# A change to a kernel

A Trainium2 kernel in Tile. Each change is traced through the code before it is run; then its result is given, and at the end why.

## The inputs

From the reference program:

~~~python
D_MODEL = 1024
BATCH = 1
SEQ = 512
DEPTH = 1
HEAD_DIM = 64
DIL_GROUPS = ((128, 1), (512, 4), (2048, 16))
DIL_HEADS = 4
DIL_WIDTH = len(DIL_GROUPS) * DIL_HEADS * HEAD_DIM
DIL_OUT = DIL_HEADS * HEAD_DIM
SWA_Q_HEADS = 16
SWA_KV_HEADS = 2
SWA_REP = SWA_Q_HEADS // SWA_KV_HEADS
SWA_WINDOW = 128
SWA_Q_WIDTH = SWA_Q_HEADS * HEAD_DIM
SWA_KV_WIDTH = SWA_KV_HEADS * HEAD_DIM
N_ALIBI_HEADS = SWA_Q_HEADS + len(DIL_GROUPS) * DIL_HEADS
ATTN_BLOCK = 128
SPLIT_SIZES = (DIL_WIDTH, DIL_WIDTH, DIL_WIDTH, SWA_Q_WIDTH, SWA_KV_WIDTH, SWA_KV_WIDTH, D_MODEL, D_MODEL)
SPLIT_POINTS = tuple(sum(SPLIT_SIZES[:i + 1]) for i in range(len(SPLIT_SIZES) - 1))
IN_COLS = sum(SPLIT_SIZES)
N_EXPERTS = 32
TOP_K = 4
D_FF = 1024
SWIGLU_LIMIT = 7.0
SWIGLU_ALPHA = 1.702
MOE_BLOCK = 128
LN_EPS = 1e-5
DEEPNORM_ALPHA = (2 * DEPTH) ** 0.25
DEEPNORM_BETA = (8 * DEPTH) ** -0.25
NEG_INF = -1e30
kernel_name = "hybrid_dilated_swa_sink_moe_deepnorm"
def setup_inputs(seed: int = 0) -> dict:
    key = jax.random.key(seed)
    ks = jax.random.split(key, 20)
    f32 = jnp.float32
    beta = DEEPNORM_BETA
    col_scale = jnp.concatenate([
        jnp.ones((2 * DIL_WIDTH,), f32), jnp.full((DIL_WIDTH,), beta, f32),
        jnp.ones((SWA_Q_WIDTH + SWA_KV_WIDTH,), f32), jnp.full((SWA_KV_WIDTH,), beta, f32),
        jnp.ones((2 * D_MODEL,), f32)])
    nrm = lambda k, shape: jax.random.normal(k, shape, f32)
    return {
        "x": nrm(ks[0], (BATCH, SEQ, D_MODEL)),
        "w_in": nrm(ks[1], (DEPTH, D_MODEL, IN_COLS)) * (D_MODEL ** -0.5) * col_scale,
        "sinks": 0.5 * nrm(ks[2], (DEPTH, SWA_Q_HEADS)),
        "w_proj_a": nrm(ks[3], (DEPTH, DIL_OUT, D_MODEL)) * (DIL_OUT ** -0.5),
        "w_proj_b": nrm(ks[4], (DEPTH, SWA_Q_WIDTH, D_MODEL)) * (SWA_Q_WIDTH ** -0.5),
        "w_out": nrm(ks[5], (DEPTH, D_MODEL, D_MODEL)) * (D_MODEL ** -0.5) * beta,
        "ln1_g": 1.0 + 0.05 * nrm(ks[6], (DEPTH, D_MODEL)),
        "ln1_b": 0.02 * nrm(ks[7], (DEPTH, D_MODEL)),
        "router_w": nrm(ks[8], (DEPTH, D_MODEL, N_EXPERTS)) * (D_MODEL ** -0.5),
        "router_b": 0.01 * nrm(ks[9], (DEPTH, N_EXPERTS)),
        "w_gate": nrm(ks[10], (DEPTH, N_EXPERTS, D_MODEL, D_FF)) * (D_MODEL ** -0.5),
        "b_gate": 0.02 * nrm(ks[11], (DEPTH, N_EXPERTS, D_FF)),
        "w_up": nrm(ks[12], (DEPTH, N_EXPERTS, D_MODEL, D_FF)) * (D_MODEL ** -0.5),
        "b_up": 0.02 * nrm(ks[13], (DEPTH, N_EXPERTS, D_FF)),
        "w_down": nrm(ks[14], (DEPTH, N_EXPERTS, D_FF, D_MODEL)) * (D_FF ** -0.5) * beta,
        "b_down": 0.02 * nrm(ks[15], (DEPTH, N_EXPERTS, D_MODEL)),
        "ln2_g": 1.0 + 0.05 * nrm(ks[16], (DEPTH, D_MODEL)),
        "ln2_b": 0.02 * nrm(ks[17], (DEPTH, D_MODEL)),
    }
def setup_inputs(seed=0):
    import zlib
    import numpy as np
    out = dict(_drawn_inputs(seed))
    spreads = {}
    factors = {'sinks': 5.587,
     'router_b': 2.882,
     'b_gate': 8.0,
     'b_up': 8.0,
     'b_down': 6.411,
     'ln2_b': 2.881}
    for name, (base, spread) in spreads.items():
        noise = np.random.default_rng([zlib.crc32(name.encode()), seed]).standard_normal(out[name].shape)
        drawn = base * np.exp(spread * noise) if base else spread * noise
        out[name] = __import__('jax').numpy.asarray(drawn.astype(out[name].dtype))
    for name, factor in factors.items():
        out[name] = (out[name] * factor).astype(out[name].dtype)
    return out
~~~

## The kernel

This version passes the check below. Parts that the changes do not touch are left out, as marked.

~~~python
from contextlib import nullcontext
import numpy as np
import concourse.bass as bass
import concourse.tile as tile
from concourse import mybir
F32 = mybir.dt.float32
F32R = mybir.dt.float32r
BF16 = mybir.dt.bfloat16
U32 = mybir.dt.uint32
I32 = mybir.dt.int32
AF = mybir.ActivationFunctionType
ALU = mybir.AluOpType
AX = mybir.AxisListType
PSUM = bass.MemoryType.PSUM
DRAM = bass.MemoryType.DRAM
P = 128
S = 512
D = 1024
KT = D // P
NE = 32
FIXED, BIG = 2, 18
R, R_SMALL = 96, 64
NT = S // P
NB_MAX = -(-(S - R_SMALL) // R)
W = 2048
ALPHA = 2.0 ** 0.25
EPS = 1e-5
FAR = 1e34
def _turns():
    big, small = list(range(FIXED, BIG)), list(range(BIG, NE))
    turns = list(range(FIXED)) + small[:2]
    middle, end = small[2:-3], small[-3:]
    for i, r in enumerate(big):
        turns += middle[i * len(middle) // len(big):(i + 1) * len(middle) // len(big)] + [r]
    return turns + end
TURNS = _turns()
SLOPES = [float(np.exp2(np.float32(-8.0) * np.float32(h) / np.float32(28))) for h in range(1, 29)]
C_ID, C_IOTA, C_COL, C_TOK = 0, 128, 256, 264
C_DST, C_GO = 272, 276
C_W = 280
M_DIL, M_SWA, M_D4, M_D16 = 0, 384, 768, 896
M_W = 1024
def decoder_kernel(tc, d):
    nc = tc.nc
    V, A, G, T = nc.vector, nc.scalar, nc.gpsimd, nc.tensor
    def mm(out, lhsT, rhs, start, stop, pos=None):
        if pos is None:
            T.matmul(out, lhsT, rhs, start=start, stop=stop)
        else:
            T.matmul(out, lhsT, rhs, start=start, stop=stop, tile_position=pos)
    cst = tc.alloc_tile_pool(name="cst", bufs=1, side="left")
    C = cst.tile([P, C_W], F32, name="C")
    ident = C[:, C_ID:C_ID + P]
    ring_a = tc.alloc_tile_pool(name="ring_a", bufs=4, side="left")
    spl = tc.alloc_tile_pool(name="spl", bufs=3, side="left")
    rt = tc.alloc_tile_pool(name="rt", bufs=1, side="left")
    last = {"load": None}
    def load_chunk(src, n, name):
        t = ring_a.tile([P, W], F32, name=name, tag="w")
        nc.sync.dma_start(t[:, :n], src[:, :n])
        return t
    turns = []
    def load_chunks(src, c0, n, name, ordered=True):
        out = []
        while len(out) < n:
            left = n - len(out)
            turn = turns.pop(next(i for i, (_, size) in enumerate(turns) if size <= left))
            turns.append(turn)
            pool, size = turn
            c = c0 + len(out)
            t = pool.tile([P, size * W], F32, name=f"{name}{c}", tag="w" if size == 1 else "v")
            with tc.issue_after(last["load"].ins) if ordered and last["load"] else nullcontext():
                last["load"] = nc.sync.dma_start(t, src[:, c * W:(c + size) * W])
            out += [[t[:, (2 * i + h) * 1024:(2 * i + h + 1) * 1024] for h in range(2)] for i in range(size)]
        return out
    def free_tiles(n):
        found = []
        while len(found) < n:
            pool, size = turn = turns.pop(0)
            turns.append(turn)
            t = pool.tile([P, size * W], F32, name=f"free{len(found)}", tag="w" if size == 1 else "v")
            found += [t[:, i * W:(i + 1) * W] for i in range(size)]
        return found[:n]
    def split_tiles(name):
        t = spl.tile([P, W], F32, name="w" + name, tag="w").bitcast(F32R)
        return t[:, :1024], t[:, 1024:]
    def split(src, n, name):
        wh, wl = split_tiles(name)
        A.copy(wh[:, :n], src)
        V.tensor_tensor(wl[:, :n], src, wh[:, :n], op=ALU.subtract)
        return wh, wl
    psA = tc.alloc_tile_pool(name="psA", bufs=2, space=PSUM)
    psS = tc.alloc_tile_pool(name="psS", bufs=2, space=PSUM)
    psT = tc.alloc_tile_pool(name="psT", bufs=2, space=PSUM)
    psO = tc.alloc_tile_pool(name="psO", bufs=2, space=PSUM)
    p_out = tc.alloc_tile_pool(name="p_out", bufs=1, side="right")
    p_x = tc.alloc_tile_pool(name="p_x", bufs=1, side="right")
    p_att = tc.alloc_tile_pool(name="p_att", bufs=1, side="right")
    warm = p_att.tile([P, S], BF16, name="warm")
    V.memset(warm, 0.0)
    A.copy(warm[:1, :8], warm[:1, :8])
    ps = psO.tile([P, S], F32, name="ps_warm", tag="o")
    for n in range(8):
        mm(ps, warm[:, :P], warm, True, True)
    oT_h = [p_out.tile([P, S], F32R, name=f"oTh{c}") for c in range(10)]
    oT_l = [p_out.tile([P, S], F32R, name=f"oTl{c}") for c in range(10)]
    xh = [p_x.tile([P, 2, S], F32R, name=f"xh{k}") for k in range(4)]
    xl = [p_x.tile([P, 2, S], F32R, name=f"xl{k}") for k in range(4)]
    def xs(part, k):
        return (xh if part == 0 else xl)[k // 2][:, k % 2, :]
    COMBOS = ((0, 0), (1, 0), (0, 1))
    def proj_tile(halves, col, ps):
        n = 0
        for hf in range(2):
            for kk in range(4):
                k = hf * 4 + kk
                for xp, wp in COMBOS:
                    w = halves[hf][wp].rearrange("p (k c) -> p k c", k=4)[:, kk, col * P:(col + 1) * P]
                    mm(ps, w, xs(xp, k), n == 0, n == 23)
                    n += 1
    def w_in_chunk(i):
        ch = load_chunk(d["w_in"][i], 2048, f"win{i}")
        return [split(ch[:, hf * 1024:(hf + 1) * 1024], 1024, f"in{i}_{hf}") for hf in range(2)]
    def first_chunk():
        ch = ring_a.tile([P, 2048], F32, name="win0", tag="w")
        halves = [split_tiles(f"in0_{hf}") for hf in range(2)]
        x_in = [ring_a.tile([P, 2048], F32, name=f"x{c}", tag="w") for c in range(2)]
        for k in range(0, KT, 2):
            x3 = x_in[k // 4][:, k % 4 * S:(k % 4 + 2) * S].rearrange("p (k s) -> p k s", k=2)
            ws = slice(k * 256, (k + 2) * 256)
            hs = slice(k % 4 * 256, (k % 4 + 2) * 256)
            nc.sync.dma_start(ch[:, ws], d["w_in"][0][:, ws])
            nc.sync.dma_start(x3, d["xT"][k // 2].rearrange("p (k s) -> p k s", k=2))
            wh, wl = halves[k // 4]
            A.copy(wh[:, hs], ch[:, ws])
            V.tensor_tensor(wl[:, hs], ch[:, ws], wh[:, hs], op=ALU.subtract)
            A.copy(xh[k // 2], x3)
            V.tensor_tensor(xl[k // 2], x3, xh[k // 2], op=ALU.subtract)
        return halves
    def qk_tile(halves, col, scale, name):
        ps = psA.tile([P, S], F32, name="ps" + name, tag="acc")
        proj_tile(halves, col, ps)
        t = p_att.tile([P, S], F32, name=name, tag="qk", bufs=10)
        A.mul(t, ps, scale)
        return t
    def tok_ap(row, g, j):
        if g == 0:
            return row[:, j * P:(j + 1) * P]
        return row.rearrange("p (i r) -> p r i", r=4)[:, j, :]
    vdil = [p_att.tile([P, NT, 256], F32, name=f"vd{g}") for g in range(3)]
    def turned_values(vT, g, out):
        ps = psT.tile([P, S], F32, name=f"vps{vT.name}", tag="t")
        for t in range(NT):
            T.transpose(ps[:, t * P:(t + 1) * P], tok_ap(vT, g, t), ident)
        A.copy(out, ps.rearrange("p (t c) -> p t c", t=NT))
    def dil_values(g):
        halves = w_in_chunk(3 + g)
        for c in range(2):
            turned_values(qk_tile(halves, c, 1.0, f"vT{g}{c}"), g, vdil[g][:, :, c * P:(c + 1) * P])
    DBLK = [(0, j, kb) for j in range(NT) for kb in (j - 1, j) if kb >= 0]
    DBLK += [(1, j, j) for j in range(NT)] + [(2, j, j) for j in range(NT)]
    def pcol(g, j, kb):
        if g == 0:
            return j * 256 + (kb - j + 1) * 128
        return 1024 + (g - 1) * 512 + j * 128
    def evac_out(ps, c):
        A.copy(oT_h[c], ps)
        V.tensor_tensor(oT_l[c], ps, oT_h[c], op=ALU.subtract)
    def dil_pair(p, qk):
        st = [p_att.tile([P, NT, 4], F32, name=f"dst{p}{g}", tag=f"dst{g}", bufs=2) for g in range(3)]
        probs = [p_att.tile([P, 2048], F32, name=f"pd{p}_{hh}", tag="probs", bufs=2) for hh in range(2)]
        for g in range(3):
            q, k = qk[g]
            for js in (((0, 1), (2, 3)) if g == 0 else ((0, 1, 2, 3),)):
                banks = [psS.tile([P, S], F32, name=f"sd{p}{hh}{g}{js[0]}", tag="s") for hh in range(2)]
                for n, j in enumerate(js):
                    for hh in range(2):
                        hs = slice(64 * hh, 64 * hh + 64)
                        if g == 0:
                            lo = max(j - 1, 0) * P
                            w = (j + 1) * P - lo
                            c0 = n * 256 + 256 - w
                            mm(banks[hh][:, c0:c0 + w], q[hs, j * P:(j + 1) * P], k[hs, lo:lo + w], True, True,
                               (64 * hh, 0))
                        else:
                            mm(banks[hh][:, j * P:(j + 1) * P], tok_ap(q[hs, :], g, j), tok_ap(k[hs, :], g, j), True,
                               True, (64 * hh, 0))
                for hh in range(2):
                    sl = SLOPES[16 + 4 * g + 2 * p + hh]
                    ps, pr = banks[hh], probs[hh]
                    if g == 0 and js[0] == 0:
                        V.scalar_tensor_tensor(pr[:, 128:512], masks[:, M_DIL:M_DIL + 384], sl,
                                               ps[:, 128:512], op0=ALU.mult, op1=ALU.add)
                        V.tensor_reduce(st[0][:, 0, hh:hh + 1], pr[:, 128:256], axis=AX.X, op=ALU.max, negate=True)
                        V.tensor_reduce(st[0][:, 1, hh:hh + 1], pr[:, 256:512], axis=AX.X, op=ALU.max, negate=True)
                    elif g == 0:
                        dst = pr[:, 512:1024].rearrange("p (b k) -> p b k", b=2)
                        V.scalar_tensor_tensor(
                            dst, masks[:, None, M_DIL + 128:M_DIL + 384].broadcast_to([P, 2, 256]), sl,
                            ps.rearrange("p (b k) -> p b k", b=2), op0=ALU.mult, op1=ALU.add)
                        V.tensor_reduce(st[0][:, 2:4, hh], dst, axis=AX.X, op=ALU.max, negate=True)
                    else:
                        m0 = M_D4 if g == 1 else M_D16
                        c0 = 1024 + (g - 1) * 512
                        dst = pr[:, c0:c0 + 512].rearrange("p (b k) -> p b k", b=4)
                        V.scalar_tensor_tensor(
                            dst, masks[:, None, m0:m0 + P].broadcast_to([P, 4, P]), sl,
                            ps.rearrange("p (b k) -> p b k", b=4), op0=ALU.mult, op1=ALU.add)
                        V.tensor_reduce(st[g][:, :, hh], dst, axis=AX.X, op=ALU.max, negate=True)
                    for j in js:
                        kb0 = max(j - 1, 0) if g == 0 else j
                        c0, c1 = pcol(g, j, kb0), pcol(g, j, j) + P
                        A.activation(pr[:, c0:c1], pr[:, c0:c1], AF.Exp, bias=st[g][:, j, hh:hh + 1],
                                     accum_out=st[g][:, j, 2 + hh:3 + hh])
        def reordered(src, n, to_dilated, name):
            ps = psO.tile([P, S], F32, name=f"rr{name}{p}", tag="o")
            for j in range(NT):
                T.transpose(tok_ap(ps[:n, :], 0 if to_dilated else 1, j), src[:, j, :], ident)
            row = p_att.tile([4, S], F32, name=f"row{name}{p}", tag="row")
            V.tensor_copy(row[:n], ps[:n, :])
            ps = psO.tile([P, S], F32, name=f"rc{name}{p}", tag="o")
            for j in range(NT):
                T.transpose(ps[:, j * n:(j + 1) * n], tok_ap(row[:n, :], 1 if to_dilated else 0, j), ident[:n, :n])
            return ps
        s0 = reordered(st[0], 4, True, "s")
        st0 = p_att.tile([P, NT, 4], F32, name=f"st0{p}", tag="st0")
        V.tensor_copy(st0, s0[:, :16].rearrange("p (j c) -> p j c", j=NT))
        sts = [st0, st[1], st[2]]
        z = p_att.tile([P, NT, 2], F32, name=f"z{p}", tag="z")
        tmp = p_att.tile([P, NT, 2], F32, name=f"ztmp{p}", tag="ztmp")
        fw = [p_att.tile([P, NT, 2], F32, name=f"fw{p}{g}", tag=f"fw{g}") for g in range(3)]
# ... lines 232 to 245 left out
        po = psO.tile([P, S], F32, name=f"po{p}", tag="o")
# ... lines 247 to 254 left out
        def values(b0, blks, turned):
            for n, (g, j, kb) in enumerate(blks):
                for hh in range(2):
                    mm(tok_ap(po[64 * hh:64 * hh + 64, :], g, j),
                       vdil[g][:, kb, (2 * p + hh) * 64:(2 * p + hh) * 64 + 64],
                       turned[hh][:, n * P:(n + 1) * P], b0 + n == 0, b0 + n == 14, (0, 64 * hh))
        for b0 in range(0, 15, 4):
            blks = DBLK[b0:b0 + 4]
            turned = []
            for hh in range(2):
                pt = psT.tile([P, S], F32, name=f"ptp{p}{hh}{b0}", tag="t")
# ... lines 266 to 268 left out
                pts = p_att.tile([P, S], F32, name=f"pts{p}{hh}{b0}", tag="pts", bufs=4)
                A.copy(pts[:, :len(blks) * P], pt[:, :len(blks) * P])
                turned.append(pts)
            todo.append((b0, blks, turned))
            if len(todo) > 1:
                values(*todo.pop(0))
        values(*todo[0])
        evac_out(po, p)
    def dil_qk(p, base):
        qk = []
        for g in range(3):
            halves = w_in_chunk(base + g) if base + g else first_chunk()
            qk.append((qk_tile(halves, 0, 0.125, f"q{p}{g}"), qk_tile(halves, 1, 1.0, f"k{p}{g}")))
        return qk
    qk0 = dil_qk(0, 0)
    masks = p_att.tile([P, M_W], F32, name="masks")
    nc.sync.dma_start(masks, d["masks"])
    nc.sync.dma_start(C, d["consts"])
    sink_bc = p_att.tile([P, 16], F32, name="sink_bc")
    nc.sync.dma_start(sink_bc, d["sinks"].partition_broadcast(P))
    nsink = p_att.tile([P, 16], F32, name="nsink")
# ... lines 290 to 298 left out
    vswa = p_att.tile([P, NT, P], F32, name="vswa")
    turned_values(vT, 0, vswa)
    def swa_probs(i, q):
        nm = p_att.tile([P, 2, NT], F32, name=f"snm{i}", tag="snm", bufs=2)
        den = p_att.tile([P, 2, NT], F32, name=f"sden{i}", tag="sden", bufs=2)
        es = p_att.tile([P, 2, NT], F32, name=f"ses{i}", tag="ses", bufs=2)
        pr = p_att.tile([P, 2048], F32, name=f"pb{i}", tag="probs", bufs=2)
        pr4 = pr.rearrange("p (h j k) -> p h j k", h=2, j=NT)
        for js in ((0, 1), (2, 3)):
            banks = [psS.tile([P, S], F32, name=f"ss{i}{js[0]}{hh}", tag="s") for hh in range(2)]
# ... lines 309 to 340 left out
    def swa_values(i, pr4, den):
        po = psO.tile([P, S], F32, name=f"pob{i}", tag="o")
        turned = []
        def values(j):
            kbs = [j] if j == 0 else [j - 1, j]
            for n, kb in enumerate(kbs):
                for hh in range(2):
                    c0 = (hh * len(kbs) + n) * P
                    mm(po[64 * hh:64 * hh + 64, j * P:(j + 1) * P], vswa[:, kb, 64 * hh:64 * hh + 64],
                       turned[j][:, c0:c0 + P], kb == kbs[0], kb == j, (0, 64 * hh))
        for j in range(NT):
# ... lines 352 to 356 left out
            pt = psT.tile([P, S], F32, name=f"ptb{i}{j}", tag="t")
# ... lines 358 to 363 left out
            pts = p_att.tile([P, S], F32, name=f"ptsb{i}{j}", tag="pts", bufs=4)
            A.copy(pts[:, :n * P], pt[:, :n * P])
            turned.append(pts)
            if j >= 2:
                values(j - 2)
# ... lines 369 to 382 left out
    ring_b = tc.alloc_tile_pool(name="ring_b", bufs=1, side="left")
    ring_m = tc.alloc_tile_pool(name="ring_m", bufs=2, side="left")
    merged = [ring_m.tile([P, 8, S], F32R, name=f"merged{c}", tag="v") for c in range(2)]
    mh = [merged[c // 4][:, c % 4, :] for c in range(KT)]
    ml = [merged[c // 4][:, 4 + c % 4, :] for c in range(KT)]
    p_gate = tc.alloc_tile_pool(name="p_gate", bufs=2, side="left")
    bh = rt.tile([96, 3072], BF16, name="bh")
    for c in range(6):
        cs = slice(c * 512, (c + 1) * 512)
        bt = p_gate.tile([96, 512], F32, name=f"bt{c}", tag="bt", bufs=1)
# ... lines 393 to 400 left out
    for dt in range(KT):
        halves = w_in_chunk(14 + dt)
        sg = []
        for n in range(2):
            ps = psA.tile([P, S], F32, name=f"psg{dt}{n}", tag="acc")
            proj_tile(halves, n, ps)
            s = p_gate.tile([P, S], F32, name=f"sg{dt}{n}", tag=f"sg{n}")
            A.activation(s, ps, AF.Sigmoid)
            sg.append(s)
        ch = load_chunk(d["w_proj"][dt], 1280, f"wpj{dt}")
        parts = [split(ch[:, hf * 640:(hf + 1) * 640], 640, f"pj{dt}_{hf}") for hf in range(2)]
        for n, cs in enumerate((range(0, 2), range(2, 10))):
            ps = psS.tile([P, S], F32, name=f"psp{dt}{n}", tag="s")
# ... lines 414 to 425 left out
    ring_c = tc.alloc_tile_pool(name="ring_c", bufs=1, side="right")
    ring_e = tc.alloc_tile_pool(name="ring_e", bufs=2, side="right")
    dpool = tc.alloc_tile_pool(name="dp", bufs=1, space=DRAM)
    y_dram = dpool.tile([S + P, D], F32, name="y_dram")
    acc_dram = dpool.tile([S + P, D], F32, name="acc_dram")
    mo1 = tc.alloc_tile_pool(name="mo1", bufs=1, side="right")
    p_y = tc.alloc_tile_pool(name="p_y", bufs=1, side="right")
    p_ln = tc.alloc_tile_pool(name="p_ln", bufs=1, side="left")
    g1 = p_ln.tile([P, D], F32, name="g1")
    b1 = p_ln.tile([P, D], F32, name="b1")
    rw = p_ln.tile([P, KT, NE], F32, name="rw")
    rb = p_ln.tile([P, NE], F32, name="rb")
    yT_tiles = [[mo1.tile([P, 4, P], F32, name=f"yTb{n}{h}", tag=("xg0", "ys0")[h], bufs=2) for h in range(2)]
                for n in range(2)]
    r_tiles = [p_y.tile([P, D], F32, name=f"r{t}") for t in range(NT)]
# ... lines 441 to 446 left out
    ubf = p_ln.tile([P, P], BF16, name="ubf")
    V.tensor_scalar(ubf, C[:, C_IOTA:C_IOTA + P], C[:, C_COL:C_COL + 1], None, op0=ALU.is_gt)
    obf = p_ln.tile([P, P], BF16, name="obf")
    G.memset(obf, 1.0)
    maskb = p_ln.tile([P, NT, NE], BF16, name="maskb")
    pos1 = rt.tile([P, NT, NE], F32, name="pos1")
    cnt = rt.tile([P, NE], F32, name="cnt")
    gat = rt.tile([P, NT, NE], F32, name="gat")
    known = rt.tile([P, NT, 2], BF16, name="known")
    G.tensor_copy(known[:, :, 0], C[:, C_TOK:C_TOK + NT])
    G.memset(known[:, :, 1], 1.0)
    def norm_stats(r, sums, sq, eps, pool, name):
        nmu = pool.tile([P, 1], F32, name="nmu" + name, tag="nmu", bufs=2)
        rs = pool.tile([P, 1], F32, name="rs" + name, tag="rs", bufs=2)
        V.tensor_scalar(nmu, sums[:, 0:1], sums[:, 1:2], -1.0 / D, op0=ALU.add, op1=ALU.mult)
        A.activation(sq, r, AF.Square, bias=nmu, accum_out=rs)
        A.activation(rs, rs, AF.Sqrt, bias=eps, scale=1.0 / D)
        V.reciprocal(rs, rs)
        return nmu, rs
    for pool in (psO, psT, psS, psA):
        pool.release()
    psM = tc.alloc_tile_pool(name="psM", bufs=1, space=PSUM, reuse_waits="tile")
    psA = tc.alloc_tile_pool(name="psA2", bufs=2, space=PSUM, reuse_waits="tile")
    psT = tc.alloc_tile_pool(name="psT2", bufs=2, space=PSUM, reuse_waits="tile")
    banks = [(psT, "t"), (psT, "t"), (psA, "acc"), (psA, "acc"), (psM, "m0"), (psM, "m1"), (psM, "m2"), (psM, "m3")]
    mix = [[banks[2 * t + n][0].tile([P, S], F32, name=f"mx{t}{n}", tag=banks[2 * t + n][1]) for n in range(2)]
           for t in range(NT)]
    def mix_step(t, k, w, ns=(0, 1)):
        for xp, wp in COMBOS:
            for n in ns:
                mm(mix[t][n], (mh if xp == 0 else ml)[k][:, t * P:(t + 1) * P], w[wp][:, n * 512:(n + 1) * 512],
                   k == 0 and (xp, wp) == (0, 0), k == KT - 1 and (xp, wp) == (0, 1))
    def norm_tile(t):
        y = r_tiles[t]
        yT = yT_tiles[t % 2]
        sums = p_ln.tile([P, 2], F32, name=f"sums{t}", tag="sums", bufs=2)
# ... lines 483 to 500 left out
        for n in range(2):
            pt = psT.tile([P, S], F32, name=f"yTp{t}{n}", tag="t")
# ... lines 503 to 506 left out
    def small(shape, name, tp, dt=F32, pool=rt):
        return pool.tile([P] + shape, dt, name=f"{name}{tp}", tag=name, bufs=2 if pool is rt else 1)
    def scratch(name, n):
        return mo.tile([P, S], F32, name=name, tag="t0h")[:, :n]
    def choose(oh, if8):
        V.tensor_tensor(oh, C[:, None, None, C_IOTA:C_IOTA + NE].broadcast_to([P, 2, 4, NE]),
                        if8[:, :, 0:4, None].broadcast_to([P, 2, 4, NE]), op=ALU.is_equal)
    def logits(pl, t, yT):
        for k in range(KT):
            mm(pl[:, t % 2 * NE:(t % 2 + 1) * NE], yT[k // 4][:, k % 4, :], rw[:, k, :], k == 0, k == KT - 1)
    def route_places(tp, pl):
# ... lines 518 to 531 left out
        pp = psA.tile([P, S], F32, name=f"pp{tp}", tag="acc")
# ... lines 533 to 552 left out
    def info_of(name, weight, pool):
        info = pool.tile([P, NT, 5], BF16, name=f"info{name}", tag="info", bufs=2)
        rest = pool.tile([P, NT], F32, name=f"rest{name}", tag="rest", bufs=2)
        V.tensor_copy(info[:, :, :2], known)
        src = weight
        for n in range(3):
            V.tensor_copy(info[:, :, 2 + n], src)
            if n < 2:
                V.tensor_tensor(rest, src, info[:, :, 2 + n], op=ALU.subtract)
                src = rest
        return info
    def w_out_splits(c):
        ch = load_chunk(d["w_out"][c], 2048, f"wo{c}")
        return [split(ch[:, kk * 1024:(kk + 1) * 1024], 1024, f"wo{c}{kk}") for kk in range(2)]
# ... lines 567 to 575 left out
    for t in range(NT):
# ... lines 577 to 580 left out
        if t % 2 == 0:
            pl = psA.tile([P, S], F32, name=f"pl{t}", tag="acc")
        logits(pl, t, yT)
        if t % 2:
            picks.append(route_places(t // 2, pl))
    pc = psA.tile([P, S], F32, name="pc", tag="acc")
    for t in range(NT):
# ... lines 588 to 593 left out
    BLOCKS = ((0, 2, y_half, acc_half), (1, 4, y_quarter, acc_quarter))
    def slots(name, n_blocks, place, which, info, pool, tag):
        out = []
        pms = []
        for n, pieces, table, _ in BLOCKS[:n_blocks]:
            oh = mo1.tile([P, NT, P], BF16, name=f"oh{n}{name}", tag=f"oh{n}", bufs=2)
# ... lines 600 to 604 left out
            pm = pool.tile([P, S], F32, name=f"pm{n}{name}", tag=tag)
            for t in range(NT):
                mm(pm[:, :info.shape[2]], oh[:, t, :], info[:, t, :], t == 0, t == NT - 1)
            dst = mo1.tile([P, 1], F32, name=f"dst{n}{name}", tag=f"dst{n}", bufs=2)
            ix = mo1.tile([P, 1], U32, name=f"ix{n}{name}", tag=f"ix{n}", bufs=4)
# ... lines 610 to 613 left out
            x = mo1.tile([P, w], F32, name=f"xg{n}{name}", tag=f"xg{n}", bufs=2)
            G.indirect_dma_start(out=x, out_offset=None, in_=table,
                                 in_offset=bass.IndirectOffsetOnAxis(ap=ix[:, 0:1], axis=0))
            out.append((x, ix, oh))
            pms.append(pm)
        sel = mo1.tile([96, 64], BF16, name=f"sel{name}", tag="sel", bufs=3)
        V.tensor_scalar(sel, C[:96, C_COL + 3:C_COL + 4].to_broadcast([96, 64]), which, None, op0=ALU.is_equal)
        return out, sel, pms
    def weight_of(name, n, pm):
        sw = mo1.tile([P, 1], F32, name=f"sw{n}{name}", tag=f"sw{n}", bufs=4)
        V.tensor_reduce(sw, pm, axis=AX.X, op=ALU.add)
        return sw
    def late_weights(e, state, info, pool, tag):
        sws = []
        for n in range(2):
            pm = pool.tile([P, S], F32, name=f"pw{n}{e}", tag=tag)
            for t in range(NT):
                mm(pm[:, :3], state[0][n][2][:, t, :], info[:, t, 2:], t == 0, t == NT - 1)
            sws.append(weight_of(e, n, pm[:, :3]))
        return sws
    def all_slots(name, n_blocks, place, which, weight, pool, tag):
        state = slots(name, n_blocks, place, which, info_of(name, weight, mo1), pool, tag)
        return state, [weight_of(name, n, state[2][n][:, 2:5]) for n in range(n_blocks)]
    def picked_columns(name, one):
        cols = []
        for what, src in (("place", pos1), ("weight", gat)):
            prod = mo1.tile([P, NT, NE], F32, name=f"{what}_of{name}", tag="prod", bufs=2)
            V.tensor_tensor(prod, src, one[:, None, :].broadcast_to([P, NT, NE]), op=ALU.mult)
            col = mo1.tile([P, NT], F32, name=f"{what}{name}", tag=what, bufs=2)
            V.tensor_reduce(col, prod, axis=AX.X, op=ALU.add)
            cols.append(col)
        return cols
    states, sws = {}, {}
# ... lines 647 to 650 left out
    psX = tc.alloc_tile_pool(name="psX", bufs=3, space=PSUM, reuse_waits="tile")
    psD = tc.alloc_tile_pool(name="psD", bufs=1, space=PSUM, reuse_waits="tile")
    psG = tc.alloc_tile_pool(name="psG", bufs=1, space=PSUM, reuse_waits="tile")
    mo = tc.alloc_tile_pool(name="mo", bufs=1, side="left", reuse_waits="tile")
    def transposed(n, src, name):
        pieces, tiles = (2, 4) if n == 0 else (4, 2)
        pt = psX.tile([P, S], F32, name=f"pt{name}", tag="t")[:, :tiles * P]
        for b in range(tiles):
            T.transpose(pt[:, b * P:(b + 1) * P], src[:, b * P:(b + 1) * P], ident)
        t = mo.tile([P, tiles, pieces, P // pieces], F32, name="t" + name, tag=f"t{n}{name[0]}")
        A.copy(t, pt.rearrange("p (b h s) -> p b h s", b=tiles, h=pieces))
        return t
    def rows_of_x(state, name):
        return [transposed(n, block[0], f"x{n}{name}") for n, block in enumerate(state[0])]
    def add_rows(ys, state):
        for n, pieces, _, acc in BLOCKS[:len(ys)]:
            G.indirect_dma_start(out=acc, out_offset=bass.IndirectOffsetOnAxis(ap=state[0][n][1][:, 0:1], axis=0),
                                 in_=ys[n], in_offset=None, compute_op=ALU.add)
    def packed_mm(n, out, lhsT, rhs, start, stop):
        pieces = 2 if n == 0 else 4
        m, w = P // pieces, D // pieces
        for h in range(pieces):
            last["mm"] = T.matmul(out[m * h:m * h + m, :], lhsT, rhs[:, h * w:(h + 1) * w], start=start, stop=stop,
                                  tile_position=(0, m * h), skip_group_check=True)
    def ffn(e, src, state, sw, xt, midway=None, next_rows=None):
        sel = state[1]
        n_blocks = len(state[0])
        chunks = load_chunks(src, 0, 8, f"we{e}_", e != "o")
        pg = [[psG.tile([P, S], F32, name=f"pga{e}{n}", tag=f"a{n}") for n in range(2)]]
        pd = [psD.tile([P, S], F32, name=f"pda{e}", tag="a")]
        if n_blocks > 1:
            pgB = psG.tile([P, S], F32, name=f"pgb{e}", tag="b")
            pg.append([pgB[:, :256], pgB[:, 256:]])
            pd.append(psD.tile([P, S], F32, name=f"pdb{e}", tag="b")[:, :256])
        def biases(n):
            for g in range(2):
                packed_mm(n, pg[n][g], sel[:, :64 if n == 0 else 32], bh[:, g * D:(g + 1) * D], n == 0 or g == 0, False)
        def products(n, g, ks=range(KT)):
            tiles = 4 if n == 0 else 2
            for k in ks:
                packed_mm(n, pg[n][g], xt[n][:, k % tiles, k // tiles, :], chunks[4 * g + k // 2][k % 2],
                          False, k == KT - 1)
        def gate_of(n):
            gt = pg[n][0]
            V.tensor_scalar(gt, gt, 7.0, None, op0=ALU.min)
            A.activation(gt, gt, AF.Gelu_apprx_sigmoid)
        def gated(n):
            gt, up = pg[n]
            h = mo.tile([P, 512 if n == 0 else 256], F32, name=f"up{n}{e}", tag=f"up{n}")
            V.tensor_scalar(h, up, 7.0, -7.0, op0=ALU.min, op1=ALU.max)
            V.scalar_tensor_tensor(h, h, 1.0, gt, op0=ALU.add, op1=ALU.mult)
            return h
        def down(n, ht, downs):
            slots_n, tiles = (64, 4) if n == 0 else (32, 2)
            packed_mm(n, pd[n], sel[:, :slots_n], bh[:, 2 * D:], True, False)
            for k in range(KT):
                packed_mm(n, pd[n], ht[:, k % tiles, k // tiles, :],
                          downs[k // 2][k % 2], False, k == KT - 1)
        def ys_of(n):
            y = mo1.tile([P, 512 if n == 0 else 256], F32, name=f"ys{n}{e}", tag=f"ys{n}", bufs=2)
            A.mul(y, pd[n], sw()[n])
            return y
        step = 4 if e == 0 else KT
        biases(0)
        for g in range(2):
            for k0 in range(0, KT, step):
                with tc.issue_after(last["mm"].ins):
                    products(0, g, range(k0, k0 + step))
                if n_blocks > 1:
                    with tc.issue_after(last["mm"].ins):
                        if (g, k0) == (0, 0):
                            biases(1)
                        products(1, g, range(k0, k0 + step))
            if g == 0:
                gate_of(0)
            else:
                hA = gated(0)
        if n_blocks > 1:
            gate_of(1)
            hB = gated(1)
        with tc.issue_after(last["mm"].ins):
            if n_blocks > 1:
                htA = transposed(0, hA, f"h0{e}")
            if midway is not None:
                midway()
            if n_blocks == 1:
                if next_rows is not None:
                    next_rows()
                htA = transposed(0, hA, f"h0{e}")
            downs = load_chunks(src, 8, 4, f"we{e}_", e != "o")
            down(0, htA, downs)
        if n_blocks > 1:
            with tc.issue_after(last["mm"].ins):
                htB = transposed(1, hB, f"h1{e}")
                if next_rows is not None:
                    next_rows()
                down(1, htB, downs)
        return [ys_of(n) for n in range(n_blocks)]
    xts = {0: rows_of_x(states[0], 0)}
    rank = rt.tile([P, NE], F32, name="rank")
    order = rt.tile([P, NE], F32, name="order")
    order_i = rt.tile([1, NE], I32, name="order_i")
    def rank_experts():
        key = mo.tile([P, NE], F32, name="key")
        table = mo.tile([P, NE, NE], BF16, name="table", tag="t0h")
        by = lambda a, other: (a[:, None, :] if other else a[:, :, None]).broadcast_to([P, NE, NE])
        number = C[:, C_IOTA:C_IOTA + NE]
        V.scalar_tensor_tensor(key, cnt, float(NE), number, op0=ALU.mult, op1=ALU.subtract)
        V.tensor_scalar(key[:, :FIXED], number[:, :FIXED], -1.0, float(NE * (S + 1)), op0=ALU.mult, op1=ALU.add)
        V.tensor_tensor(table, by(key, True), by(key, False), op=ALU.is_gt)
        V.tensor_reduce(rank, table, axis=AX.X, op=ALU.add)
        V.tensor_tensor(table, by(rank, True), by(number, False), op=ALU.is_equal)
        V.tensor_tensor(table, table, by(number, True), op=ALU.mult)
        V.tensor_reduce(order, table, axis=AX.X, op=ALU.add)
        V.tensor_copy(order_i, order[0:1])
    G.dma_start(acc_dram[(NT - 1) * P:S, :], r_tiles[NT - 1])
    rank_experts()
    for tp in range(2):
        route_weights(tp, *picks[tp])
    first_info = [info_of(e, gat[:, :, e], mo1) for e in range(FIXED)]
    p_y.release()
    ring_d = tc.alloc_tile_pool(name="ring_d", bufs=1, side="right", reuse_waits="tile")
    turns += [(ring_b, 2), (ring_b, 1), (ring_e, 2), (ring_e, 2), (ring_c, 1)] + [(ring_a, 1)] * 4
    turns += [(ring_m, 2)] * 2 + [(ring_d, 2)] + [(spl, 1)] * 3
    ln2 = []
    def ln2_rows():
        row, out = free_tiles(2)
        ones = mo.tile([1, P], F32, name="ones")
        G.memset(ones, 1.0)
        nc.sync.dma_start(row[:1, :D], d["ln2_g"][None, :])
        nc.sync.dma_start(row[:1, D:], d["ln2_b"][None, :])
        for n in range(4):
            cs = slice(n * 512, (n + 1) * 512)
            ps = (psG, psD)[n % 2].tile([P, S], F32, name=f"psl{n}", tag="b")
            mm(ps, ones, row[:1, cs], True, True)
            A.copy(out[:, cs], ps)
        ln2.extend((out[:, :D], out[:, D:]))
    def expert(i):
        def midway():
            if i == 0:
                for e in range(FIXED):
                    sws[e] = late_weights(e, states[e], first_info[e], psX, "t")
            if i == NE - 1:
                ln2_rows()
            if i + 2 < NE:
                r = TURNS[i + 2]
                one = mo1.tile([P, NE], F32, name=f"one{i + 2}", tag="one", bufs=2)
                V.tensor_scalar(one, rank, float(r), None, op0=ALU.is_equal)
                place, weight = picked_columns(i + 2, one)
                states[i + 2], sws[i + 2] = all_slots(i + 2, 2 if r < BIG else 1, place[:, :, None],
                                                      order[:96, r:r + 1], weight, psX, "t")
        def next_rows():
            if i + 1 < NE:
                xts[i + 1] = rows_of_x(states[i + 1], i + 1)
        if i < FIXED:
            src = d["w_exp"][i]
        else:
            with tc.issue_after(last["load"].ins):
                er = nc.values_load(order_i[:, TURNS[i]:TURNS[i] + 1], engines=[mybir.EngineType.SP], min_val=0,
                                    max_val=NE - 1)
            src = d["w_exp"][bass.ds(er, 1)][0]
        return ffn(i, src, states[i], lambda: sws[i], xts.pop(i), midway, next_rows)
    with tc.issue_after(last["yT"].ins), tc.issue_after(last["place"].ins):
        add_rows(expert(0), states[0])
    for i in range(1, NE - 1):
        add_rows(expert(i), states[i])
    ys_last, = expert(NE - 1)
    free = free_tiles(3)
    goes = free[0][:, :S]
    to = mo.tile([P, 1], F32, name="to")
    to_t = mo.tile([P, NT], F32, name="to_t")
    V.tensor_copy(to, states[NE - 1][0][0][1])
    V.tensor_scalar(to, to, C[:, C_GO:C_GO + 1], None, op0=ALU.subtract)
    for t in range(NT):
        V.tensor_scalar(to_t[:, t:t + 1], to, 0.5, float(-t * P), op0=ALU.mult, op1=ALU.add)
        V.tensor_scalar(goes[:, t * P:(t + 1) * P], C[:, C_IOTA:C_IOTA + P], to_t[:, t:t + 1], None, op0=ALU.is_equal)
    r_last = [free[1 + t // 2][:, t % 2 * D:(t % 2 + 1) * D] for t in range(NT)]
    def load_sums():
        for t in range(NT):
            nc.sync.dma_start(r_last[t], acc_dram[t * P:(t + 1) * P, :])
    with tc.issue_after(last["load"].ins):
        load_sums()
    cap = mo.tile([P, NE], F32, name="cap")
    V.tensor_scalar(cap, rank, float(BIG), None, op0=ALU.is_lt)
    V.tensor_scalar(cap, cap, float(R - R_SMALL), float(R_SMALL), op0=ALU.mult, op1=ALU.add)
    V.tensor_tensor(cnt, cnt, cap, op=ALU.subtract)
    cum = [mo.tile([P, NE], F32, name=f"cum{n}") for n in range(2)]
    V.tensor_scalar(cum[0], cnt, 0.0, None, op0=ALU.is_gt)
    for j in range(1, NB_MAX):
        V.scalar_tensor_tensor(cum[0], cnt, float(j * R), cum[0], op0=ALU.is_gt, op1=ALU.add)
    for n, step in enumerate((1, 2, 4, 8, 16)):
        a, b = cum[n % 2], cum[1 - n % 2]
        V.tensor_copy(b[:, :step], a[:, :step])
        V.tensor_tensor(b[:, step:], a[:, step:], a[:, :NE - step], op=ALU.add)
    cum = cum[1]
    total = mo.tile([1, 1], I32, name="total")
    V.tensor_copy(total, cum[0:1, NE - 1:NE])
    blk = mo.tile([P, 1], F32, name="blk")
    V.memset(blk, 0.0)
    n_more = nc.values_load(total, min_val=0, max_val=NT * 4 * P // R_SMALL)
    with tc.If(n_more > 0):
        with tc.For_i(0, n_more, 1):
            done = mo.tile([P, NE], F32, name="done")
            eb = mo.tile([P, 1], F32, name="eb")
            base = mo.tile([P, 1], F32, name="base")
            ei = mo.tile([1, 1], I32, name="ei")
            V.tensor_scalar(done, cum, blk, None, op0=ALU.is_le)
            V.tensor_reduce(eb, done, axis=AX.X, op=ALU.add)
            V.tensor_copy(ei, eb[0:1])
            V.tensor_tensor(done, done, cum, op=ALU.mult)
            V.tensor_reduce(base, done, axis=AX.X, op=ALU.max)
            V.tensor_tensor(base, blk, base, op=ALU.subtract)
            V.tensor_scalar(blk, blk, 1.0, None, op0=ALU.add)
            one = mo.tile([P, NE], F32, name="one")
            V.tensor_scalar(one, C[:, C_IOTA:C_IOTA + NE], eb, None, op0=ALU.is_equal)
            first = mo.tile([P, 1], F32, name="first")
            V.tensor_tensor(done, cap, one, op=ALU.mult)
            V.tensor_reduce(first, done, axis=AX.X, op=ALU.add)
            V.scalar_tensor_tensor(base, base, float(R), first, op0=ALU.mult, op1=ALU.add)
            place, weight = picked_columns("o", one)
            V.tensor_scalar(place, place, base, None, op0=ALU.subtract)
            er = nc.values_load(ei, engines=[mybir.EngineType.SP], min_val=0, max_val=NE - 1)
            state, sw = all_slots("o", 2, place[:, :, None], eb[:96], weight, psX, "t")
            ys = ffn("o", d["w_exp"][bass.ds(er, 1)][0], state, lambda: sw, rows_of_x(state, "o"))
            add_rows(ys, state)
        load_sums()
    banks = [(psG, "a0"), (psG, "a1"), (psG, "b"), (psD, "b"), (psX, "t"), (psX, "t"), (psX, "t"), (psD, "a")]
    def last_rows(t):
        r = r_last[t]
        part_sums = mo.tile([P, 2], F32, name=f"fsums{t}", tag="fsums", bufs=NT)
        for n in range(2):
            cs = slice(n * 512, (n + 1) * 512)
            pool, tag = banks[2 * t + n]
            ps = pool.tile([P, S], F32, name=f"psf{t}{n}", tag=tag)
            half = slice(64 * n, 64 * n + 64)
            mm(ps, goes[half, t * P:(t + 1) * P], ys_last[half, :], True, True, (64 * n, 0))
            V.scalar_tensor_tensor(r[:, cs], ps, 1.0, r[:, cs], op0=ALU.mult, op1=ALU.add,
                                   accum_out=part_sums[:, n:n + 1])
        sq = mo.tile([P, 512], F32, name=f"fsq{t}", tag=("up0", "t0h")[t % 2]).bitcast(BF16)
        return norm_stats(r, part_sums, sq, C[:, C_COL + 5:C_COL + 6], mo, f"f{t}")
    def last_norm(t, nmu, rs):
        r = r_last[t]
        g, b = ln2
        if t < NT - 1:
            V.tensor_tensor(nmu, nmu, rs, op=ALU.mult)
            A.activation(r, r, AF.Identity, bias=nmu, scale=rs)
        for n in range(2):
            cs = slice(n * 512, (n + 1) * 512)
            if t < NT - 1:
                V.tensor_tensor(r[:, cs], r[:, cs], g[:, cs], op=ALU.mult)
                V.tensor_tensor(r[:, cs], r[:, cs], b[:, cs], op=ALU.add)
            else:
                V.scalar_tensor_tensor(r[:, cs], r[:, cs], nmu, g[:, cs], op0=ALU.add, op1=ALU.mult)
                V.scalar_tensor_tensor(r[:, cs], r[:, cs], rs, b[:, cs], op0=ALU.mult, op1=ALU.add)
            nc.sync.dma_start(d["out"][t * P:(t + 1) * P, cs], r[:, cs])
    A.activation(blk[:1], C[:1, C_COL:C_COL + 1], AF.Sqrt)
    stats = [last_rows(t) for t in range(2)]
    for t in range(NT):
        if t + 2 < NT:
            stats.append(last_rows(t + 2))
        last_norm(t, *stats[t])
    for pool in (ring_d, mo1, ring_e, ring_c):
        pool.release()
    for pool in (mo, psG, psD, psX, dpool, ring_m, ring_b, rt, spl, ring_a, cst):
        pool.release()
def _consts():
    i = np.arange(P)
    c = np.zeros((P, C_W), np.float32)
    c[:, C_ID:C_ID + P] = np.eye(P)
    c[:, C_IOTA:C_IOTA + P] = i[None, :]
    c[:, C_COL] = i
    c[:, C_COL + 1] = S + i
    c[:, C_COL + 2] = S // 2 - (S + i)
    c[:, C_TOK:C_TOK + NT] = i[:, None] + P * np.arange(NT)[None, :] - S // 2
    c[:, C_COL + 3] = i % 32
    c[:, C_COL + 4] = EPS
    c[:, C_COL + 5] = EPS / ALPHA ** 2
    for n, m in enumerate((64, 32)):
        pieces = P // m
        c[:, C_DST + 2 * n + 1] = pieces * S + i
        c[:, C_DST + 2 * n] = pieces * S // 2 + i // m - (pieces * S + i)
    c[:, C_GO] = i // 64
    m = np.zeros((P, M_W), np.float32)
    far = lambda dist, ok: np.where(ok, -dist, -FAR)
    q, k = i[:, None], i[None, :]
    w = q - np.arange(256)[None, :] + P
    for c0, most in ((M_DIL, 128), (M_SWA, 127)):
        m[:, c0:c0 + P] = far(q - k, q >= k)
        m[:, c0 + P:c0 + 384] = far(w, (w >= 0) & (w <= most))
    m[:, M_D4:M_D4 + P] = far(4 * (q - k), q >= k)
    m[:, M_D16:M_D16 + P] = far(4 * (q - k), (q >= k) & ((q - k) % 4 == 0))
    return c, m
def _layout(x, w_in, sinks, w_proj_a, w_proj_b, w_out, ln1_g, ln1_b, router_w, router_b,
            w_gate, b_gate, w_up, b_up, w_down, b_down, ln2_g, ln2_b):
# ... lines 945 to 948 left out
    def add(*cols):
        w = np.concatenate(cols, axis=1)
        chunks.append(w.reshape(2, 4, P, 256).transpose(2, 0, 1, 3).reshape(P, 2048))
    tile_of = lambda a, i: a[:, i * P:(i + 1) * P]
    for g in range(3):
# ... lines 954 to 983 left out
def kernel(**inputs):
    import concourse.bacc as _bacc
    from concourse.bass_utils import run_bass_kernel_spmd as _run
    nc = _bacc.Bacc("TRN2", target_bir_lowering=False, num_devices=1)
    arrays = {f"in_{k}_dram": v for k, v in _layout(**inputs).items()}
    d = {k[3:-5]: nc.dram_tensor(k, v.shape, mybir.dt.from_np(v.dtype), kind="ExternalInput").ap()
         for k, v in arrays.items()}
    d["out"] = nc.dram_tensor("out_0_dram", (S, D), F32, kind="ExternalOutput").ap()
    with tile.TileContext(nc) as tc:
        decoder_kernel(tc, d)
    r = _run(nc, [arrays], core_ids=[0])
    return r.results[0]["out_0_dram"].reshape(1, S, D)
~~~

## The check

Each version is built for the chip and then run in the instruction-level simulator with its race detector on. The run must end, and the outputs must be finite and agree with the reference within bounds. A version can fail by a data race, a semaphore race, a deadlock, NaN or inf, wrong values, a read of memory that it has not written, or a refusal by the build. The simulator fills memory that was never written with NaN and refuses most reads of bytes that still belong to an earlier tile. Tile gives a tile its slot at its first write; tiles of one tag take their slots in the order in which the code first writes them, while other ready work may be reordered; a deadlock over slots is found when the kernel is built.

## Change 1, to the kernel above

~~~diff
--- before.py
+++ after.py
@@ -76,8 +76,7 @@
     def free_tiles(n):
         found = []
         while len(found) < n:
-            pool, size = turn = turns.pop(0)
-            turns.append(turn)
+            pool, size = turns.pop(0)
             t = pool.tile([P, size * W], F32, name=f"free{len(found)}", tag="w" if size == 1 else "v")
             found += [t[:, i * W:(i + 1) * W] for i in range(size)]
         return found[:n]
@@ -790,8 +789,6 @@
             if i == 0:
                 for e in range(FIXED):
                     sws[e] = late_weights(e, states[e], first_info[e], psX, "t")
-            if i == NE - 1:
-                ln2_rows()
             if i + 2 < NE:
                 r = TURNS[i + 2]
                 one = mo1.tile([P, NE], F32, name=f"one{i + 2}", tag="one", bufs=2)
@@ -802,6 +799,8 @@
         def next_rows():
             if i + 1 < NE:
                 xts[i + 1] = rows_of_x(states[i + 1], i + 1)
+        if i == NE - 1:
+            ln2_rows()
         if i < FIXED:
             src = d["w_exp"][i]
         else:
~~~

### Trace

1. The diff, hunk by hunk.
- `free_tiles`: the popped turn is no longer appended, so each entry it takes leaves `turns` for good. It touches the ring pools' tags "w" and "v".
- `midway`: the call `if i == NE - 1: ln2_rows()` goes.
- `expert`: the same call now stands before `src`, hence before expert 31's chunk loads. It touches the ring tile of `row` and `out`, tile `ones`, PSUM tags "b" of psG and psD, and the SP, GpSimd, PE and ACT queues.

2. The ring entries. `turns` starts as B2 b1 E2 E2 c1 a1×4 M2 M2 D2 s1×3: 15 entries, 21 chunks. Each expert takes 8, then 4, and picks the first entry with `size <= left`. By hand:
- Expert 0 takes B b E E c, then a a a a.
- Expert 2 takes E E c a a a, then a M s, skipping M and D because one chunk is left.
- After expert 4 the list is D s B b E c E a a a a M s M s.
- Experts 5 to 11 lead back to exactly that list, so the period is 7.
- After expert 30 the list equals that after expert 9: M s D s B b E c E a a a a M s.

3. `free_tiles(2)` in `ln2_rows` now pops the front M. One 2-chunk tile of ring_m gives both `row` and `out`. The remaining list is s D s B b E c E a a a a M s, 19 chunks. Expert 31's first call takes s D s B b (7), skips E, takes c (8). Its second takes E E. The list is then a a a a M s s D s B b c E E.

4. `free_tiles(3)` pops a a a. Left: a M s s D s B b c E E, 16 chunks. The overflow `ffn("o", ...)` takes a M s s D s (8), then B b c (4). `next(...)` always finds an entry, so no StopIteration arises. Neither call takes a removed entry.

5. Does a held tile block a later tile of its tag? ring_m has `bufs=2`. Expert 30 loads one M tile in its second call; the ln2 tile comes next and stays live until `last_norm`; the loop's M tile is the only one after it. By strict rotation that one gets expert 30's slot, and from a free pool the same. ring_a has `bufs=4`: three free tiles, then one loop tile, which gets the fourth slot. Nothing needs the slot of a tile read only later, so no slot cycle forms.

6. Can `row` get its slot in time? Expert 29 used both M slots (as expert 8 does: M s M s D). Expert 30's M takes one, `row` the other. Its release hangs on expert 29's products, which precede and do not depend on ln2. The SP queue can hold the row DMAs behind expert 30's loads without a cycle: none of expert 30's or 29's readers waits on ln2.

7. The first writes of the three ring_a tiles run `goes`, then `r_last`. Code order has `V.tensor_scalar(goes[...])` before `load_sums()`. `goes` needs only `states[NE - 1]` and `C`, both made before; it does not need `r_last`. Closed. All four a slots were last used by expert 30 and are released by its products.

8. PSUM. Are psG and psD tag "b" busy when `psl0` is written? `TURNS` ends with three small ranks, so experts 29, 30 and 31 have one block and do not make `pgB` or `pdb`. Expert 28's are finished by its `gated(1)` and `ys_of(1)`. `psl2` waits for the copy of `psl0`, which waits for nothing later. Each `mm(ps, ones, ..., True, True)` starts its own group in a bank apart from a0, a1 and psD "a", so the zero-region clearing that the Trainium skill's PSUM page describes touches no open accumulation.

9. Ordering lost by leaving the `issue_after(last["mm"].ins)` block: it was an issue hint. The data edges remain: DMA to `row`, matmul from `row[:1, cs]`, `A.copy` to `out[:, cs]`, V reads in `last_norm`. The matmul reads only partition 0, and the two DMAs write all 2048 columns of it. `out` is fully written by four copies of 512. No unwritten byte is read.

10. `last["load"]` is not set by `ln2_rows`, so the register load of `er` and expert 31's chain still follow expert 30's last load. With `i == NE - 1` `midway` now does nothing; `ln2` is filled before `g, b = ln2`. `ones` is the same tile in `mo`, so space is unchanged.

11. Loop lifetime. `ln2`, `goes` and `r_last` live across `tc.For_i`; step 4 shows the loop's 12 chunks lie in other entries. Capacity: 2 + 3 + 16 = 21, of which the loop needs 12.

12. Weighing: no fault was met. The riskiest access is the ln2 tile held in ring_m while the overflow body allocates an M tile; the count in step 5 closes it, with `bufs=2` and only one later tile. The forecast is that the version passes.

Verdict before the run: it passes the check (chance of passing: 90 in 100).

### Result

The version passed the check.

## Why change 1 passed

A near version deadlocked:

~~~text
DeadlockException: Deadlock detected!
Tile weo_1_11227 (needed by I-11120, BassTileConditionalBlock from kernel.py::851) is waiting for a slot of tag 'v' of pool 'ring_m' (bufs=2); only 1 of that tag's slots is held (by free0_10948), but this control-flow block can't start until as many are free as its body uses.
If the tiles on a line above must be live at the same time, raise bufs= for their tag or give some of them another tag.
  line 992, in kernel: with tile.TileContext(nc) as tc:
~~~

From that version to this one:

~~~diff
--- before.py
+++ after.py
@@ -77,6 +77,5 @@
         found = []
         while len(found) < n:
-            pool, size = turn = turns.pop(0)
-            turns.append(turn)
+            pool, size = turns.pop(0)
             t = pool.tile([P, size * W], F32, name=f"free{len(found)}", tag="w" if size == 1 else "v")
             found += [t[:, i * W:(i + 1) * W] for i in range(size)]
~~~

The likeliest break was the overflow loop: `ln2` stays live across `tc.For_i`, and its tile occupies one of ring_m's two slots. `turns.pop(0)` without an append keeps that safe. After expert 30 the list begins with an M entry (ring_m), which `ln2_rows` removes for good. Once expert 31 and `free_tiles(3)` have drawn, the body's list is a M s s D s B b c E E. Its 8 chunks are a M s s D s and its 4 are B b c: one ring_m tile, one slot needed, one free.

The near version differs only by `turns.append(turn)`. There the M entry goes back to the end, and the body's list starts a M s M s D. Its first call takes a M s M s s: two ring_m tiles, while `free0_10948` holds a slot. The message says this: `weo_1_11227` waits on tag 'v' of `ring_m` (bufs=2), and the block cannot start until as many slots are free as its body uses. That rule comes from the message.

In the kernel before the change the append was harmless: called in `midway`, `ln2_rows` drew b and E. The body drew M s M s D, then s B b, never the E entry holding `out`; b's row was already consumed.

On a chip. No chip run of this version is shown, and a pass in the simulator leaves that open.

The trace in hindsight. Steps 3, 4 and 5 decided it. Recounted, the list has 15 entries and 21 chunks, repeats every 7 experts, and after expert 30 is as after expert 9. The overflow body then takes a M s s D s and B b c, one ring_m tile beside the held one.

Step 5 tested slots as a rotation or a free pool; the near version's message adds the stricter demand that all the body's slots be free before the block starts, and the count meets that too. The build settles the slot doubts of steps 5 to 7. Step 8's claim that experts 29, 30 and 31 have one block recounts from `TURNS`. No step rested on left-out lines.

To carry over. When a change alters which ring entries are taken for tiles that live across a `tc.For_i`, replay the list to the loop and check per tag that the slots held outside plus those the body uses fit `bufs`.
